# A change to a kernel

A Trainium2 kernel in raw Bass. Each change is traced through the code before it is run; then its result is given, and at the end why.

## The inputs

From the reference program:

~~~python
D_MODEL = 1024
BATCH = 1
SEQ = 1024
DEPTH = 1
CHUNK = 64
HEAD_DIM = 64
RWKV_WIDTH = D_MODEL // 2
RWKV_HEADS = RWKV_WIDTH // HEAD_DIM
ATTN_WIDTH = D_MODEL - RWKV_WIDTH
ATTN_HEADS = ATTN_WIDTH // HEAD_DIM
KV_HEADS = 2
GQA_GROUP = ATTN_HEADS // KV_HEADS
KV_WIDTH = KV_HEADS * HEAD_DIM
WINDOW = 128
WINDOW_CHUNKS = WINDOW // CHUNK
DECAY_LORA = 64
AAA_LORA = 64
GATE_LORA = 128
D_FF = -(-8 * D_MODEL // (3 * 256)) * 256
NORM_EPS = 1e-6
GN_EPS = 64e-5
L2_EPS = 1e-12
NEG_INF = -1e30
RWKV_IN_WIDTH = 3 * RWKV_WIDTH + DECAY_LORA + AAA_LORA + GATE_LORA
IN_WIDTH = RWKV_IN_WIDTH + ATTN_WIDTH + 2 * KV_WIDTH
kernel_name = "hybrid_rwkv7_swa_sink_alibi_block"
_drawn_inputs = setup_inputs
def setup_inputs(seed: int = 0) -> dict:
    key = jax.random.key(seed)
    ks = jax.random.split(key, 24)
    nrm = lambda k, shape, s: jax.random.normal(k, shape, jnp.float32) * s
    L = DEPTH
    return {
        "x": nrm(ks[0], (BATCH, SEQ, D_MODEL), 1.0),
        "norm_mix_g": 1.0 + nrm(ks[1], (L, D_MODEL), 0.02),
        "w_in": nrm(ks[2], (L, D_MODEL, IN_WIDTH), D_MODEL ** -0.5),
        "mu_shift": jax.random.uniform(ks[3], (L, RWKV_IN_WIDTH), jnp.float32),
        "w0": nrm(ks[4], (L, RWKV_WIDTH), 0.5),
        "w_up": nrm(ks[5], (L, DECAY_LORA, RWKV_WIDTH), DECAY_LORA ** -0.5),
        "a0": nrm(ks[6], (L, RWKV_WIDTH), 0.5),
        "a_up": nrm(ks[7], (L, AAA_LORA, RWKV_WIDTH), AAA_LORA ** -0.5),
        "g_up": nrm(ks[8], (L, GATE_LORA, RWKV_WIDTH), GATE_LORA ** -0.5),
        "k_k": 0.85 + nrm(ks[9], (L, RWKV_WIDTH), 0.05),
        "k_a": 1.0 + nrm(ks[10], (L, RWKV_WIDTH), 0.05),
        "r_k": nrm(ks[11], (L, RWKV_HEADS, HEAD_DIM), 0.1),
        "gn_g": 1.0 + nrm(ks[12], (L, RWKV_WIDTH), 0.02),
        "gn_b": nrm(ks[13], (L, RWKV_WIDTH), 0.02),
        "sinks": nrm(ks[14], (L, ATTN_HEADS), 1.0),
        "w_out": nrm(ks[15], (L, D_MODEL, D_MODEL), D_MODEL ** -0.5),
        "norm_ffn_g": 1.0 + nrm(ks[16], (L, D_MODEL), 0.02),
        "w_gate_up": nrm(ks[17], (L, D_MODEL, 2 * D_FF), D_MODEL ** -0.5),
        "w_down": nrm(ks[18], (L, D_FF, D_MODEL), D_FF ** -0.5),
        "norm_final_g": 1.0 + nrm(ks[19], (D_MODEL,), 0.02),
    }
def setup_inputs(seed=0):
    import zlib
    import numpy as np
    out = dict(_drawn_inputs(seed))
    spreads = {}
    factors = {'norm_mix_g': 3.053,
     'k_k': 36.311,
     'gn_g': 21.847,
     'gn_b': 21.98,
     'sinks': 25.272,
     'norm_ffn_g': 4.128,
     'norm_final_g': 8.056}
    for name, (base, spread) in spreads.items():
        noise = np.random.default_rng([zlib.crc32(name.encode()), seed]).standard_normal(out[name].shape)
        drawn = base * np.exp(spread * noise) if base else spread * noise
        out[name] = __import__('jax').numpy.asarray(drawn.astype(out[name].dtype))
    for name, factor in factors.items():
        out[name] = (out[name] * factor).astype(out[name].dtype)
    return out
~~~

## The kernel

This version passes the check below. Parts that the changes do not touch are left out, as marked.

~~~python
from contextlib import ExitStack
import numpy as np
import concourse.bass as bass
from concourse import mybir
ALU = mybir.AluOpType
ACT = mybir.ActivationFunctionType
AX_X = mybir.AxisListType.X
F32 = mybir.dt.float32
F32R = mybir.dt.float32r
U32 = mybir.dt.uint32
P = 128
T = 1024
D = 1024
NT = T // P
KD = D // P
# ... lines 16 to 22 left out
FF = 2816
HALF = 512
KF = FF // P // 2
CHUNKS = [(0, 4), (4, 8), (8, KF)]
# ... lines 27 to 63 left out
def hybrid_block(nc, x_t, par_in, w_in, w0, w_up, a_up, g_up, sinks, w_out, w_gate_up, w_down, norm_final_g,
                 consts, bias_in, out):
    root = ExitStack()
    def sem(name):
        return root.enter_context(nc.semaphore(name))
    BASE = (nc.sbuf_base + 31) // 32 * 32
    K = 1024
    def at(name, kb, shape, dt=F32):
        return nc.alloc_sbuf_tensor_at(name, shape, dt, offset=BASE + int(kb * K))
# ... lines 73 to 76 left out
    hb_dram = nc.dram_tensor("hid_scratch", (8, KF, P, HALF), F32, kind="Internal").ap()
    ws_dram = nc.dram_tensor("down_sums", (KD // 2, 4, P, KF * P), F32, kind="Internal").ap()
    d_i = nc.dram_tensor("inv_scratch", (2 * 64 * (16 * P + 16),), F32, kind="Internal").ap()
    with root:
        bank = [root.enter_context(nc.psum_tensor(f"bank{b}", [P, HALF], F32)) for b in range(8)]
        full = [sem(f"bank_full{b}") for b in range(8)]
        free = [sem(f"bank_free{b}") for b in range(8)]
        class Jobs:
# ... lines 85 to 108 left out
            def claim(self, pe, job, t):
                b = self.bank_of[job]
                pe.wait_ge(free[b], self.before(job, t))
                return bank[b]
            def done(self, mm, job):
                mm.then_inc(full[self.bank_of[job]], 1)
            def result(self, eng, job, t):
                b = self.bank_of[job]
                eng.wait_ge(full[b], self.before(job, t) + 1)
                return bank[b]
# ... lines 119 to 174 left out
        tm = at("tm", 112, [P, 2, HALF])
        vo = at("vo", 149.5, [P, W])
        st8 = at("st8", 148.5, [P, 10, H])
        snk = at("snk", 151.75, [P, H])
        mix = at("mix", 152, [P, 8, T])
        prod = at("prod", 184, [P, 2, HALF])
        sb = [at("scores0", 88, [P, H, BAND]), at("scores1", 197, [P, H, BAND]), at("scores2", 102, [P, H, BAND])]
        rnx = at("rnx", 116, [P, 2, 4, 2, HD])
        sgt0, einv0, ecs0 = at("sgt0", 197, [P, W]), at("einv0", 149.5, [P, NP, P]), small[:, 44:48]
        gT = vT
        KB = at("KB", 88, [P, H, 2, P])
        NB = [at("NB0", 128, [P, H, 2, P]), at("NB1", 96, [P, H, 2, P])]
        Ts1, Ts2 = at("Ts1", 104, [P, H, P]), at("Ts2", 108, [P, H, P])
        X, XT = at("X", 112, [P, H, P]), at("XT", 116, [P, H, P])
        ein, einv = at("ein", 120, [P, NP, P + 1]), at("einv", 123, [P, NP, P])
        bt, kt_, rs_, us_ = (at(n, kb, [P, W]) for n, kb in (("bt", 126), ("kt", 136), ("rs", 138), ("us", 140)))
        S, Sn = at("S", 142, [P, NP, P]), at("Sn", 144, [P, NP, P])
        oc, osq, on = at("oc", 146, [P, H, HD]), at("osq", 148, [P, H, HD]), at("on", 150, [P, H, HD])
        sgt, vtk = at("sgt", 188, [P, W]), at("vtk", 190, [P, W])
        sm = at("sm", 192, [P, 4, H])
        mean, var, rstd, expo = (sm[:, i, :] for i in range(4))
        ecs, ems, facs = (at(n, 192.25 + 0.125 * i, [P, NT, NP]) for i, n in enumerate(("ecs", "ems", "facs")))
        ar7 = at("ar7", 193, [P, 2, NP, P])
        LA, LV, LM, LY = (at(n, kb, [64, w]) for n, kb, w in (("LA", 203, 320), ("LV", 204.25, 320), ("LM", 205.5, 512),
                                                              ("LY", 192.75, 64)))
        lid = cst[0:64, C_LID:C_LID + 256]
        mhi, mlo = at("mhi", 8, [P, KD, T], F32R), at("mlo", 40, [P, KD, T], F32R)
        x1 = at("x1", 72, [P, KD, T])
        RING2 = 104
        x1hi, x1lo = at("x1hi", 128, [P, KD, T], F32R), at("x1lo", 160, [P, KD, T], F32R)
        xsq = at("xsq", 192, [P, 2, T])
        dg2 = at("dg2", 192, [P, NT, P])
        rsb2 = at("rsb2", 200, [P, T])
        rms2 = small[:, 48:56]
        sil = at("sil", 192, [P, T])
        hid = [at("hid0", 124, [P, T]), at("hid1", 196, [P, T])]
        gat = [at("gat0", 5.0625, [P, HALF]), at("gat1", 204, [P, HALF])]
        thi, tlo = at("thi", 8, [P, 4, 4, HALF], F32R), at("tlo", 40, [P, 4, 4, HALF], F32R)
        ahi, alo = at("ahi", 72, [P, 7, HALF], F32R), at("alo", 86, [P, 7, HALF], F32R)
        sum1, sum2 = at("sum1", 100, [P, HALF]), at("sum2", 102, [P, HALF])
        raw_a = at("raw_a", 104, [P, 4, HALF])
        strips = at("strips", 128, [P, 4, 2, HALF])
        strips_b = at("raw_b", 160, [P, 4, 2, HALF])
        raw_b = strips_b[:, :, 1, :]
        p1 = [strips[:, i, 1, :] for i in range(2)]
        p5, sum4 = (strips[:, i, 1, :] for i in (2, 3))
        wsum = at("wsum", 128, [P, 2, 4, HALF])
        rt = at("rt", 115.5, [P, 4, HALF])
        strips_c = at("land_e", 144, [P, 4, 2, HALF])
        hraw = at("hraw", 172, [P, KF, HALF])
        comb = [(at("ch0", 8, [P, KF, HALF], F32R), at("cl0", 40, [P, KF, HALF], F32R)),
                (at("ch1", 128, [P, KF, HALF], F32R), at("cl1", 150, [P, KF, HALF], F32R))]
        dw_raw = [at("dwr0", 104, [P, KF, P]), at("dwr1", 109.5, [P, KF, P])]
        dw_hi = [at("dwh0", 72, [P, KF, P], F32R), at("dwh1", 78, [P, KF, P], F32R)]
        dw_lo = [at("dwl0", 86, [P, KF, P], F32R), at("dwl1", 92, [P, KF, P], F32R)]
        q1 = [at(f"q1_{q}", kb, [P, HALF]) for q, kb in enumerate((100, 102, 84, 98))]
        def quarter(name, *kbs):
            return [at(f"{name}_{q}", kb, [P, HALF]) for q, kb in enumerate(kbs)]
        blocks = {(1, 0): quarter("c12", 30, 32, 34, 36), (1, 1): quarter("c22", 62, 64, 66, 68),
                  (0, 0): quarter("c11", 38, 70, 116, 118), (0, 1): quarter("c21", 120, 122, 124, 126)}
        res = [at("res0", 196, [P, HALF]), at("res1", 198, [P, HALF])]
# ... lines 236 to 242 stand in the diff
                self.raw = at(f"{tag}_raw", kb, [P, 2, KD, P])
                self.hi = at(f"{tag}_whi", kb + 8, [P, 2, KD, P], F32R)
                self.lo = at(f"{tag}_wlo", kb + 16, [P, 2, KD, P], F32R)
                self.landed = [sem(f"{tag}_landed{s}") for s in range(2)]
                self.hi_ready = sem(f"{tag}_hi")
                self.lo_ready = sem(f"{tag}_lo")
        class Layer:
            def __init__(self, ring, view, kt, turns, follows=None, banks=(0, 1, 2, 3), prev=None):
                self.first = follows.n if follows else 0
                self.ring, self.view, self.kt, self.t0, self.n = ring, view, kt, ring.turns - self.first, self.first + turns
                ring.turns += turns
                self.J = Jobs([(f"{s}{h}", banks[2 * s + h]) for s in range(2) for h in range(2)])
                self.J.end(turns)
                self.J.start = [n - self.first * per for n, per in zip(self.J.start, self.J.per)]
                self.follows, self.prev = follows, prev
            def load(self, sp, s, turn, tile, rows=0, first=False):
                if not first:
                    sp.wait_ge(self.ring.lo_ready, 2 * turn + (2 * self.t0 + s - 1))
                sp.dma_start(self.ring.raw[:, s, 0:self.kt, :],
                             self.view[bass.ds(tile, 1), :, rows:rows + self.kt, :].rearrange("o p k c -> (o p) k c")
                             ).then_inc(self.ring.landed[s], 16)
            def split_hi(self, act, s, turn, first=False):
                act.wait_ge(self.ring.landed[s], 16 * turn + (16 * self.t0 + 16))
                if isinstance(turn, int) and turn == self.first and self.follows is not None:
                    self.follows.J.result(act, f"{s}1", turn - 1)
                elif isinstance(turn, int) and turn == 0 and self.prev is not None:
                    self.prev.J.result(act, f"{s}1", self.prev.n - 1)
                elif not first:
                    act.wait_ge(full[self.J.bank_of[f"{s}1"]], self.J.before(f"{s}1", turn))
                act.activation(self.ring.hi[:, s, 0:self.kt, :], self.ring.raw[:, s, 0:self.kt, :], ACT.Copy
                               ).then_inc(self.ring.hi_ready, 1)
            def split_lo(self, dve, s, turn):
                dve.wait_ge(self.ring.hi_ready, 2 * turn + (2 * self.t0 + s + 1))
                dve.tensor_tensor(self.ring.lo[:, s, 0:self.kt, :], self.ring.raw[:, s, 0:self.kt, :],
                                  self.ring.hi[:, s, 0:self.kt, :].bitcast(F32), ALU.subtract
                                  ).then_inc(self.ring.lo_ready, 1)
            def products(self, pe, s, turn, ahi, alo, ready=None, after=None):
                for half in range(2):
                    self.half(pe, s, half, turn, ahi, alo, ready if half == 0 else None)
                    if after is not None:
                        after(half)
            def half(self, pe, s, half, turn, ahi, alo, ready=None):
                pe.wait_ge(self.ring.lo_ready, 2 * turn + (2 * self.t0 + s + 1))
                o = self.J.claim(pe, f"{s}{half}", turn)
                c = slice(half * HALF, half * HALF + HALF)
                n, i = 3 * self.kt, 0
                for k in range(self.kt):
                    if ready is not None:
                        ready(k)
                    for wpart, apart in ((self.ring.hi, ahi), (self.ring.hi, alo), (self.ring.lo, ahi)):
                        mm = pe.matmul(o[:, :], wpart[:, s, k, :], apart[:, k, c], start=i == 0, stop=i == n - 1)
                        i += 1
                self.J.done(mm, f"{s}{half}")
            def some(self, pe, s, half, turn, ahi, alo, ks, low, high, ready):
                if low == 0:
                    pe.wait_ge(self.ring.lo_ready, 2 * turn + (2 * self.t0 + s + 1))
                    self.J.claim(pe, f"{s}{half}", turn)
                c = slice(half * HALF, half * HALF + HALF)
                for n in range(low, high):
                    if s == half == 0:
                        ready(n)
                    for i, (wpart, apart) in enumerate(((self.ring.hi, ahi), (self.ring.hi, alo), (self.ring.lo, ahi))):
                        mm = pe.matmul(bank[self.J.bank_of[f"{s}{half}"]][:, :], wpart[:, s, ks[n], :], apart[:, ks[n], c],
# ... lines 306 to 334 left out
        def stage1_sync(sp):
            for k in range(KD):
                sp.dma_start(xin[:, k, :], x_t[:, k, :]).then_inc(s_x[k], 16)
                if k == 0:
                    sp.dma_start(par[:, :], par_in).then_inc(s_par, 16)
                    for s in range(2):
                        IN0.load(sp, s, 0, s, first=True)
            sp.dma_start(cst[:, :], consts).then_inc(s_cst, 16)
        def stage1_scalar(act):
# ... lines 344 to 363 left out
            for k in range(KD):
                if k >= 4:
                    act.wait_ge(s_acc1, max(1, k - 4))
                act.activation(xsq0[:, k % 4, :], xin[:, k, :], ACT.Square).then_inc(s_sqk, 1)
# ... lines 368 to 370 left out
            ins = act.activation(small[:, 8:16], b[:, 0:NT], ACT.Sqrt, bias=small[:, 32:33], scale=1.0 / D)
            JR.read(ins, "col")
        def stage1_tensor(pe):
            def ready(k):
                pe.wait_ge(s_hl, k + 1)
            def part(s, k):
                for half in range(2):
                    c = slice(half * HALF, half * HALF + HALF)
                    b = IN0.J.claim(pe, f"{s}{half}", 0) if k == 0 else bank[2 * s + half]
# ... lines 380 to 413 left out
        def stage1_vector(dve):
# ... lines 415 to 436 left out
            for k in range(1, KD):
# ... lines 438 to 440 left out
                dve.tensor_tensor(rsb[:, :], xsq0[:, 0, :] if k == 1 else rsb[:, :], xsq0[:, k % 4, :], ALU.add
# ... lines 442 to 480 left out
        def down_sums(pool):
            for n, (q, (k0, k1)) in enumerate(SUMS):
                w11, w12, w21, w22 = (wsum[:, n % 2, i, 0:(k1 - k0) * P] for i in range(4))
                pool.wait_ge(s_raw[n % 2], 32 * (n // 2) + 32)
                pool.tensor_tensor(w22, w21, w22, ALU.add).then_inc(s_sums, 1)
# ... lines 486 to 536 left out
        def stage2_scalar(act):
# ... lines 538 to 542 left out
            def squares(p):
                if p:
                    act.wait_ge(s_ssp, p)
                act.activation(sq[:, :], kT[:, p, :], ACT.Square, scale=par[:, R_KK + p:R_KK + p + 1]).then_inc(s_sqr, 1)
# ... lines 547 to 579 left out
        def stage2_vector(dve):
            order = steps.on(dve)
            order(dve.memset(praw[:, :, 0:4], 0.0))
# ... lines 583 to 590 left out
            def shift(s, turn, dst, mu, layer=IN):
# ... lines 592 to 596 left out
                order(dve.tensor_tensor(pdif[:, :], praw[:, s, 3:3 + T], praw[:, s, 4:4 + T], ALU.subtract))
                dve.scalar_tensor_tensor(dst, pdif[:, :], mu, praw[:, s, 4:4 + T], ALU.mult, ALU.add
# ... lines 599 to 602 left out
            for i, layer in enumerate((IN0, IN1)):
                order.tile(i, 2)
# ... lines 605 to 608 left out
            with dve.Fori(2, nsh - 1) as i:
                order.tile(i, 2)
# ... lines 611 to 613 left out
            order.leave(nsh - 1)
# ... lines 615 to 618 left out
            order(dve.memset(vpad[:, 0:HD], 0.0))
            order(dve.memset(vpad[:, HD + T:], 0.0))
# ... lines 621 to 635 left out
            def decay(*tiles):
                for n in tiles:
# ... lines 638 to 640 left out
                    VT.read(dve.tensor_tensor(sgo[:, n % 2, :], b[:, :], w0b[:, :], ALU.add), f"sg{n}")
# ... lines 642 to 652 left out
            order(dve.tensor_scalar(omka, par[:, R_KA:R_KA + NP], -1.0, 1.0, ALU.mult, ALU.add))
# ... lines 654 to 656 left out
        def stage2_tensor(pe):
# ... lines 658 to 666 left out
            def sums(p):
# ... lines 668 to 670 left out
                for t in range(NT):
                    mm = pe.matmul(bank[7][:, 8 * t + 2 * p:8 * t + 2 * p + 2], sq[:, t * P:(t + 1) * P],
# ... lines 673 to 706 left out
        class Plan:
            def __init__(self, order):
                self.at, count = {}, list(Jobs.base)
                for job, t, b in order:
# ... lines 711 to 713 left out
            def claim(self, pe, job, t):
                b, n = self.at[job, t]
                pe.wait_ge(free[b], n)
                return bank[b]
            def done(self, mm, job, t):
                mm.then_inc(full[self.at[job, t][0]], 1)
            def result(self, eng, job, t):
                b, n = self.at[job, t]
                eng.wait_ge(full[b], n + 1)
                return bank[b]
            def bank(self, job, t):
                return bank[self.at[job, t][0]]
# ... lines 726 to 770 left out
        def stage3_tensor(pe):
# ... lines 772 to 799 left out
            def body(t, live, prep, ahead):
# ... lines 801 to 814 left out
                def values(p):
# ... lines 816 to 818 left out
                    for e in range(2):
                        for j in range(2):
                            mm = pe.matmul(bank[6][HD * e:HD * e + HD, p * P:(p + 1) * P],
# ... lines 822 to 866 left out
        def stage3_scalar(act):
# ... lines 868 to 888 left out
            def body(t, live, prep, ahead):
                n = t + 1
                def exps(*hs):
# ... lines 892 to 894 left out
                    for h in hs:
# ... lines 896 to 898 left out
                        act.activation(sb[n % 3][:, h, :], sb[n % 3][:, h, :], ACT.Exp, bias=st8[:, k + 1, h:h + 1],
                                       accum_out=st8[:, k + 3, h:h + 1]).then_inc(s_pe, 1)
# ... lines 901 to 917 left out
                if live:
                    p, c = unit(t)
                    act.wait_ge(s_gm, t + 1)
                    A.read(act.activation(vT[:, p, c], bank[7][:, :], ACT.Copy, scale=par[:, R_GG + p:R_GG + p + 1]), "g", t)
# ... lines 922 to 943 left out
        def stage3_vector(dve):
            order = steps.on(dve)
# ... lines 946 to 950 left out
            def body(t, live, prep, ahead):
                n, m = t + 1, t + 2
                p, c = unit(n)
                if live:
# ... lines 955 to 957 left out
                    order(dve.tensor_tensor(st8[:, k, :], st8[:, k, :], st8[:, k - 1, :], ALU.add))
# ... lines 959 to 964 left out
                if prep:
# ... lines 966 to 970 left out
                    order(dve.tensor_tensor(kT[:, p, c], kT[:, p, c], tm[:, n % 2, :], ALU.mult))
# ... lines 972 to 975 left out
                if ahead:
# ... lines 977 to 982 left out
                    for q in range(NP):
                        b = A.result(dve, f"sc{q}", m)
                        for i in range(2):
                            h = 4 * (q // 2) + q % 2 + 2 * i
                            ins = dve.tensor_tensor_reduce(sc[:, h, c0:BAND], b[:, i * BAND + c0:(i + 1) * BAND],
                                                           bias[:, h, c0:BAND], HD ** -0.5, snk[:, h:h + 1], ALU.add, ALU.max,
# ... lines 989 to 992 left out
                if prep:
                    order(dve.scalar_tensor_tensor(ab[:, p, c], kkn[:, p, c], -1.0, ab[:, p, c], ALU.mult, ALU.mult))
# ... lines 995 to 998 left out
                    dve.scalar_tensor_tensor(mix[:, p, c], mix[:, p, c], par[:, R_GB + p:R_GB + p + 1], b[:, :],
                                             ALU.add, ALU.mult).then_inc(s_gm, 1)
# ... lines 1001 to 1151 left out
        def cleared(pool, first, end):
# ... lines 1153 to 1156 left out
            for n, (m, value) in enumerate(((expo, -0.5), (NB[0][:, :, :, :], 0.0), (S[:, :, :], 0.0),
                                            (NB[1][:, :, :, :], 0.0), (Ts1[:, :, :], 0.0), (KB[:, :, :, :], 0.0),
                                            (Ts2[:, :, :], 0.0), (Sn[:, :, :], 0.0))):
                if first <= n < end:
# ... lines 1161 to 1165 left out
        def stage5_gpsimd(pool):
            cleared(pool, 5, 8)
            pool.wait_ge(s_z5, 8)
            for t in range(NT):
                pool.wait_ge(s_var, t + 1)
                pool.sem_inc(s_seen, 1)
                pool.tensor_scalar(rstd, var, 1.0 / HD, GN_EPS, ALU.mult, ALU.add).then_inc(s_rstd, 1)
# ... lines 1173 to 1306 left out
        def stage5_scalar(act):
# ... lines 1308 to 1318 left out
            for t in range(NT):
# ... lines 1320 to 1330 left out
                act.activation(rs_[low, :], bank[0][low, :], ACT.Copy).then_inc(s_rlow, 1)
                act.wait_ge(s_u, t + 1)
                act.activation(us_[low, :], bank[2][low, :], ACT.Copy).then_inc(s_ulow, 1)
# ... lines 1334 to 1337 left out
                if last:
                    for s in range(2):
                        OUT.split_hi(act, s, 0, first=True)
# ... lines 1341 to 1347 left out
                act.activation(osq[:, :, :], oc[:, :, :], ACT.Square).then_inc(s_osq, 1)
                if t + 1 < NT - 1:
                    tokens(t + 1)
        def stage5_vector(dve):
            order = steps.on(dve)
# ... lines 1353 to 1362 left out
            def updates(n, t):
                for g in range(2):
                    b = C.result(dve, f"y{n}{g}", t).rearrange("p (h n) -> p h n", h=4)
                    v = halves(XT[:, 4 * g:4 * g + 4, :], n, 1)
                    C.read(dve.tensor_tensor(v, halves(b, n, 1), v, ALU.add), f"y{n}{g}", t)
            def lanes(t):
# ... lines 1369 to 1382 left out
                def square(start, w):
                    return LY[:, start:start + w * w].rearrange("p (k j) -> p k j", k=w)
# ... lines 1385 to 1387 left out
                order(dve.tensor_tensor(LV[:, 0:n], LA[:, 0:n], lid, ALU.add))
                order(dve.tensor_tensor(diag(LV, 2, 17), diag(LV, 2, 17), two, ALU.add))
                order(dve.tensor_tensor(two_b, diag(LA, 1, 1), diag(LV, 19, 16), ALU.mult))
                for k in range(2):
                    v = diag(LV, 3, 1)[:, :, 0]
                    order(dve.tensor_tensor(v, v, two_b[:, :, k], ALU.add))
                for w, count in ((4, 2), (8, 1)):
# ... lines 1395 to 1398 left out
                    order(ins)
                    order(dve.tensor_reduce(LY[:, 0:count * w * w],
                                            LM[:, 0:count * w ** 3].rearrange("p (i k) -> p i k", k=w), AX_X, ALU.add))
                    for o, cu, sq_ in at_:
                        ins = dve.tensor_tensor(cube(cu, w), left(block(LV, o, w), w), right(square(sq_, w), w), ALU.mult)
                    order(ins)
                    for o, cu, sq_ in at_:
                        ins = dve.tensor_reduce(block(LV, o + w, w), cube(cu, w), AX_X, ALU.add)
                    order(ins)
                rows = LM.rearrange("p (i a j) -> p a i j", a=2, j=BLK)
                order(dve.tensor_copy(rows[:, 0, :, :], LV[:, 0:n].rearrange("p (i j) -> p i j", i=BLK)))
# ... lines 1410 to 1414 left out
            def outputs(t):
# ... lines 1416 to 1420 left out
                dve.tensor_tensor(mix[:, 0:NP, tok(t)], oc[:, :, :].rearrange("p (a b) n -> p a (b n)", a=NP),
                                  mix[:, 0:NP, tok(t)], ALU.add).then_inc(s_mix, 1)
# ... lines 1423 to 1432 left out
            for t in range(NT):
# ... lines 1434 to 1454 left out
                if not last:
# ... lines 1456 to 1458 left out
                    for e in range(2):
                        r = slice(HD * e, HD * e + HD)
                        ins = dve.tensor_tensor(Sn[r, :, r], b[r, :].rearrange("p (a n) -> p a n", a=NP)[:, :, r],
                                                S[r, :, r], ALU.add)
# ... lines 1463 to 1467 left out
                order(dve.tensor_reduce(mean, o, AX_X, ALU.add))
                order(dve.tensor_scalar(mean, mean, 1.0 / HD, None, ALU.mult))
# ... lines 1470 to 1476 left out
                dve.tensor_reduce(var, osq[:, :, :], AX_X, ALU.add).then_inc(s_var, 1)
# ... lines 1478 to 1503 left out
        def stage6_sync(sp):
# ... lines 1505 to 1507 left out
            for s in range(2):
                OUT.load(sp, s, 0, s, first=True)
# ... lines 1510 to 1543 left out
        def stage6_scalar(act):
# ... lines 1545 to 1551 left out
            for k in range(KD):
# ... lines 1553 to 1558 left out
                act.activation(xsq[:, k % 2, :], x1[:, k, :], ACT.Square).then_inc(s_xsq, 1)
# ... lines 1560 to 1566 left out
            N2.read(act.activation(rms2, b[:, 0:NT], ACT.Sqrt, bias=small[:, 32:33], scale=1.0 / D), "col")
# ... lines 1568 to 1570 left out
        def stage6_vector(dve):
            for n in range(4, KD):
                mix_low(dve, n)
            def add_squares(k):
# ... lines 1575 to 1577 left out
                dve.tensor_tensor(rsb2[:, :], xsq[:, 0, :] if k == 1 else rsb2[:, :], xsq[:, k % 2, :], ALU.add
                                  ).then_inc(s_acc, 1)
            for k in range(KD):
# ... lines 1581 to 1584 left out
                for half in range(2):
                    b = OUT.J.result(dve, f"{s}{half}", turn)
                    v = x1[:, k, half * HALF:(half + 1) * HALF]
                    OUT.J.read(dve.tensor_tensor(v, b[:, :], v, ALU.add), f"{s}{half}")
# ... lines 1589 to 1612 left out
        s_raw, s_sums, s_ahi, s_alo, s_part = [sem("s7_raw0"), sem("s7_raw1")], sem("s7_sums"), sem("s7_ahi"), sem(
# ... lines 1614 to 1622 left out
        gu_order, slot, place, parts = [], {}, {}, {}
        for i, j in enumerate(("p1", "p6", "p5", "p2", "p7", "p3", "p4")):
            slot[j] = i
        def count_products():
# ... lines 1627 to 1632 left out
            for c, q in enumerate(q for q in run if q[0] in ("p1", "p6", "p5", "p7")):
                parts[q] = c
# ... lines 1635 to 1639 left out
        TURN = ("p1", "p6", "p7", "p5", "p3", "p2", "p4")
# ... lines 1641 to 1644 left out
        D2 = Plan([("p1", q, 4 + q) for q in range(4)] + [("y", q, q) for q in range(4)] + [("z", q, 4 + q) for q in range(4)]
# ... lines 1646 to 1654 left out
        def product_done(eng, j, n):
            if (j, n) in parts:
                eng.wait_ge(s_part, parts[j, n] + 1)
# ... lines 1658 to 1669 left out
        def load_weights(sp, m):
            j, q = TURN[m // 4], m % 4
# ... lines 1672 to 1675 left out
            else:
                o, k = {"p1": (2 * q, 0), "p2": (2 * q, KF), "p4": (2 * q + 1, KF)}[j]
                src = w_down[o, :, k:k + KF, :]
            sp.dma_start(dw_raw[m % 2][:, :, :], src).then_inc(ring2.landed[m % 2], 16)
        def load_hidden(sp, j, c, dst):
            k0, k1 = CHUNKS[c]
            sp.dma_start(dst, hb_dram[HB[TURN[j]], k0:k1, :, :].rearrange("k p n -> p k n")).then_inc(s_hland[c], 16)
        def unit_done(eng, m):
            j, q = TURN[m // 4], m % 4
            if j in PART2:
                eng.wait_ge(s_part, len(parts) + PART2[j] + q + 1)
            else:
                D2.result(eng, CHAIN2[j], q)
# ... lines 1689 to 1720 left out
        def stage7_sync(sp):
# ... lines 1722 to 1729 left out
            def spill(f):
                sp.wait_ge(s_hida, f + 1)
                sp.wait_ge(s_hidb, f + 1)
                dst = hb_dram[0:8:7, f, :, :] if f < KF else hb_dram[1:3, f - KF, :, :]
# ... lines 1734 to 1749 left out
            for n in range(PAIRS):
# ... lines 1751 to 1758 left out
                k = n + 1 - KF
                if k >= 0:
                    keep_sums(k)
                if 0 <= k + 1 < KF:
# ... lines 1763 to 1773 left out
            sp.wait_ge(s_tst, 16 * (KF - 1))
# ... lines 1775 to 1777 left out
            keep_sums(KF - 1)
            sp.wait_ge(s_tst, 16 * KF)
            load_hidden(sp, 1, 2, hraw[:, 8:KF, :])
        def stage7_gpsimd(pool):
            for n in range(PAIRS):
# ... lines 1783 to 1788 left out
                pool.tensor_tensor(sum1[:, :], r[:, 2, :], r[:, 3, :], ALU.add).then_inc(s_sums, 1)
# ... lines 1790 to 1796 left out
        def stage7_scalar(act):
# ... lines 1798 to 1823 left out
            def keep_p1(n):
# ... lines 1825 to 1827 left out
                act.activation(p1[n % 2], V.bank("X", n)[:, :], ACT.Copy).then_inc(s_p1, 1)
# ... lines 1829 to 1831 left out
            for n in range(PAIRS):
# ... lines 1833 to 1838 left out
                act.activation(p5, V.bank("Z", n)[:, :], ACT.Copy).then_inc(s_p5, 1)
# ... lines 1840 to 1860 left out
        def stage7_vector(dve):
# ... lines 1862 to 1885 left out
            def first_sums(f):
                k = f - KF
# ... lines 1888 to 1892 left out
            def second_sums(f):
                k = f - KF
# ... lines 1895 to 1913 left out
            for n in range(PAIRS):
                f, more = n + PLAIN, n + 1 < PAIRS
                h = hid_of(f)
                x, y, z = (V.bank(name, n)[:, :] for name in ("X", "Y", "Z"))
# ... lines 1918 to 1920 left out
                dve.tensor_tensor(gat[1][:, :], y, p1[n % 2], ALU.add).then_inc(s_u2, 1)
# ... lines 1922 to 1924 left out
                if f - 1 >= KF:
# ... lines 1926 to 1932 left out
                if more:
                    low("p5", n + 1)
                    if f - 1 >= KF:
# ... lines 1936 to 1941 left out
                dve.tensor_tensor(h[:, highs], y, p1[n % 2], ALU.add).then_inc(s_u3, 1)
# ... lines 1943 to 1946 left out
                dve.tensor_tensor(h[:, highs], h[:, highs], p5, ALU.add).then_inc(s_c22, 1)
# ... lines 1948 to 1951 left out
                V.read(dve.tensor_tensor(gat[1][:, :], z, gat[1][:, :], ALU.add), "Z", n)
# ... lines 1953 to 1961 left out
                product_done(dve, "p4", n)
                V.read(dve.tensor_tensor(h[:, lows], y, p1[n % 2], ALU.add), "Y", n)
                dve.wait_ge(s_sil, 2 * f + 2)
                dve.wait_ge(s_c22, n + 1)
                dve.tensor_tensor(h[:, highs], h[:, highs], sil[:, highs], ALU.mult).then_inc(s_hidb, 1)
                V.emptied(dve, "Y", n)
                dve.tensor_tensor(h[:, lows], h[:, lows], sil[:, lows], ALU.mult).then_inc(s_hida, 1)
                if n + 2 < PAIRS:
                    low("p1", n + 2)
                elif not more:
                    weights_low(dve, 1)
                    first_sums(f)
                    second_sums(f)
        def stage7_tensor(pe):
            GUC.products_late(pe, 0, x1hi, x1lo, lambda k: pe.wait_ge(s_x1lo, k + 1), norm2_tensor(pe))
            for s in range(2):
                GUC.products(pe, s, 1, x1hi, x1lo)
            early, late = slice(0, HALF), slice(HALF, T)
            half_of = {"p1": (x1hi[:, 0:4, early], x1lo[:, 0:4, early]), "p2": (x1hi[:, 4:8, early], x1lo[:, 4:8, early]),
                       "p3": (x1hi[:, 4:8, late], x1lo[:, 4:8, late])}
            for i, j in enumerate(("p6", "p5", "p7", "p4")):
                half_of[j] = thi[:, i, :, :], tlo[:, i, :, :]
            def product(j, n):
                pe.wait_ge(s_alo, place[j, n] + 1)
                name = CHAIN[j]
                b, opens = V.bank(name, n), j in ("p1", "p6", "p5")
                if opens:
                    V.claim(pe, name, n)
                else:
                    pe.wait_ge({"p2": s_p1, "p7": s_u2, "p3": s_p5, "p4": s_u3}[j], n + 1)
                whi, wlo = (m[:, slot[j], :].rearrange("p (k c) -> p k c", k=4) for m in (ahi, alo))
                bhi, blo = half_of[j]
                for k in range(4):
                    for i, (w, m) in enumerate(((whi, bhi), (whi, blo), (wlo, bhi))):
                        mm = pe.matmul(b[:, :], w[:, k, :], m[:, k, :], start=opens and k == 0 and i == 0,
                                       stop=not (j, n) in parts and k == 3 and i == 2, skip_group_check=True)
                if (j, n) in parts:
                    mm.then_inc(s_part, 1)
                else:
                    V.done(mm, name, n)
            pe.wait_ge(s_tlo, 4)
            product("p1", 0)
            for n in range(PAIRS):
                product("p6", n)
                product("p5", n)
                product("p2", n)
                product("p7", n)
                product("p3", n)
                if n + 1 < PAIRS:
                    product("p1", n + 1)
                product("p4", n)
        s_gf, s_sq8, s_sum, s_rms, s_inv, s_fa, s_fb, s_out = (
            sem(f"s8_{n}") for n in ("gain", "sq", "sum", "rms", "inv", "fin_a", "fin_b", "out"))
        UNITS = [(4, NT), (0, 2), (2, 4)]
        def side(t, g):
            return fin[:, t, :].rearrange("p (a b c) -> p a b c", b=2, c=P)[:, :, g, :]
        def gain(g):
            return gfin.rearrange("p (a b c) -> p a b c", b=2, c=P)[:, :, g, :]
        def tiles(ap):
            return ap.rearrange("p (a c) -> p a c", c=P)
        def by_tokens(pe, half, g, first=0, end=4):
            pe.wait_ge(s_added, {(1, 1): 4, (1, 0): 8, (0, 0): 12, (0, 1): 12 + end}[half, g])
            for n in range(4):
                b = D2.bank(f"f{half}{g}", n) if first else D2.claim(pe, f"f{half}{g}", n)
                for q in range(first, end):
# ... lines 2027 to 2032 stand in the diff
                if i >= 2:
                    sp.wait_ge(s_added, i - 1)
                sp.dma_start(res[i % 2][:, :], x_dram[:, 2 * q + o, half * HALF:(half + 1) * HALF]).then_inc(s_res[i % 2], 16)
            for m in range(2, 4 * len(TURN)):
                j, q = m // 4, m % 4
                if m + 2 < 4 * len(TURN):
                    load_weights(sp, m + 2)
                jj, c = (j + 1, 2) if q == 0 else (j + 2, q - 2)
                if c >= 0 and 2 <= jj < len(TURN):
                    sp.wait_ge(s_cl, 3 * jj - 3 + c + 1)
                    load_hidden(sp, jj, c, landed(jj, c))
                if m == 10:
                    spilled(sp, FF // P - 1)
                    residual(0)
                    residual(1)
                elif m >= 14:
                    residual(m - 12)
                if m == 24:
                    sp.wait_ge(s_cl, 3 * len(TURN))
                    sp.dma_start(gfin[:, :], norm_final_g.unsqueeze(0).to_broadcast([P, D])).then_inc(s_gf, 16)
            for i, t in enumerate((4, 5, 6, 7, 0, 1, 2, 3)):
                sp.wait_ge(s_fa, i + 1)
                if t >= 4:
                    sp.wait_ge(s_pg, 4 * NT + i + 1)
                else:
                    sp.wait_ge(s_fb, t + 1)
                sp.dma_start(out[0, t * P:(t + 1) * P, :], fin[:, t, :]).then_inc(s_out, 16)
            sp.wait_ge(s_out, 16 * NT)
        def stage8_gpsimd(pool):
            pool.wait_ge(s_inv, 1)
            for n in range(4):
                t = 4 + n
                D2.emptied(pool, "f11", n)
                pool.tensor_scalar(side(t, 1), side(t, 1), st[:, 3, t:t + 1], None, ALU.mult).then_inc(s_pg, 1)
        def stage8_tensor(pe):
            for m in range(4 * len(TURN)):
                j, q = m // 4, m % 4
                name = TURN[j]
                chain, opens = CHAIN2[name], name in ("p1", "p6", "p5", "p2")
                hi, lo = comb[j % 2]
                pe.wait_ge(ring2.lo_ready, W0 + m + 1)
                if opens:
                    D2.claim(pe, chain, q)
                else:
                    pe.wait_ge(s_pread, {"p7": 0, "p4": 4, "p3": 8}[name] + q + 1)
                b = D2.bank(chain, q)
# ... lines 2079 to 2085 stand in the diff
                                       stop=name not in PART2 and k == KF - 1 and i == 2, skip_group_check=True)
                if name in PART2:
                    mm.then_inc(s_part, 1)
                else:
                    D2.done(mm, chain, q)
                if 24 <= m < 27:
                    by_tokens(pe, *((1, 0), (1, 1), (0, 0))[m - 24])
            by_tokens(pe, 0, 1, 3, 4)
        def stage8_scalar(act):
            def square(half, g, n):
# ... lines 2096 to 2101 stand in the diff
                act.wait_ge(s_sum, u + 1)
                act.activation(st[:, 2, c], st[:, 2, c], ACT.Sqrt, bias=small[:, 32:33], scale=1.0 / D).then_inc(s_rms, 1)
            def first_columns(u):
                act.wait_ge(s_inv, u + 1)
                for t in range(*UNITS[u]):
                    act.activation(side(t, 0), tiles(xo[:, t, :]), ACT.Copy, scale=st[:, 3, t:t + 1]).then_inc(s_fa, 1)
            for m in range(4 * len(TURN)):
                j, q = m // 4, m % 4
                if 1 <= m < 4 * len(TURN) - 1:
                    weights_high(act, m + 1)
                if q and j + 1 < len(TURN):
                    hidden_high(act, j + 1, q - 1)
                if j == 0:
                    b = D2.result(act, "p1", q)
                    D2.read(act.activation(q1[q][:, :], b[:, :], ACT.Copy), "p1", q)
                if m >= 25:
                    for n in range(4):
                        square(*((1, 0), (1, 1), (0, 0))[m - 25], n)
                if m == 26:
# ... lines 2121 to 2130 stand in the diff
        def stage8_vector(dve):
            order = steps.on(dve)
            def scale_of(half):
                return rsb2[:, half * HALF:(half + 1) * HALF]
            def final(c, half, i):
                order(dve.tensor_tensor(c, c, scale_of(half), ALU.mult))
                dve.wait_ge(s_res[i % 2], 16 * (i // 2) + 16)
                dve.tensor_tensor(c, c, res[i % 2][:, :], ALU.add).then_inc(s_added, 1)
            def combine(m):
                name, q = TURN[m // 4], m % 4
                a = q1[q][:, :]
                c12, c22, c11, c21 = (blocks[k][q][:, :] for k in ((1, 0), (1, 1), (0, 0), (0, 1)))
                if name == "p1":
                    return
                unit_done(dve, m)
                b = D2.bank(CHAIN2[name], q)[:, :]
                if name == "p6":
                    D2.emptied(dve, "p1", q)
                    dve.tensor_tensor(c12, b, a, ALU.add).then_inc(s_pread, 1)
                elif name == "p7":
                    dve.tensor_tensor(c22, b, a, ALU.add).then_inc(s_pread, 1)
                elif name == "p5":
                    dve.wait_ge(s_pread, 4 + q + 1)
                    dve.tensor_tensor(c22, b, c22, ALU.add).then_inc(s_pread, 1)
                    dve.wait_ge(s_pread, 8 + q + 1)
                    final(c22, 1, q)
                elif name == "p3":
                    D2.read(dve.tensor_tensor(c12, b, c12, ALU.add), "z", q)
                    D2.emptied(dve, "z", q)
                    final(c12, 1, 4 + q)
                elif name == "p2":
                    if q == 0:
                        dve.wait_ge(s_tst, 16 * KF)
                    D2.read(dve.tensor_tensor(c11, b, a, ALU.add), "x", q)
                    D2.emptied(dve, "x", q)
                    final(c11, 0, 8 + q)
                elif q < 3:
                    if q == 0:
                        spilled(dve, FF // P - 2)
                    order(dve.tensor_tensor(c21, b, a, ALU.add))
                    final(c21, 0, 12 + q)
                else:
                    order(dve.tensor_tensor(c21, b, scale_of(0), ALU.mult))
                    dve.tensor_tensor(c21, c21, a, ALU.add).then_inc(s_added, 1)
            def gained(half, g):
                dve.wait_ge(s_gf, 16)
                for n in range(4):
                    t = 4 * half + n
                    b = D2.result(dve, f"f{half}{g}", n)
                    dve.wait_ge(s_sq8, {(1, 0): 0, (1, 1): 4, (0, 0): 8}[half, g] + n + 1)
                    D2.read(dve.tensor_tensor(side(t, 1) if g else tiles(xo[:, t, :]), tiles(b), gain(g), ALU.mult),
# ... lines 2182 to 2188 stand in the diff
                dve.wait_ge(s_rms, u + 1)
                dve.reciprocal(st[:, 3, c], st[:, 2, c]).then_inc(s_inv, 1)
                dve.wait_ge(s_inv, u + 1)
            def last_columns(t):
                b = D2.result(dve, "f01", t)
                dve.scalar_tensor_tensor(side(t, 1), tiles(b), st[:, 3, t:t + 1], gain(1), ALU.mult, ALU.mult
                                         ).then_inc(s_fb, 1)
            for m in range(4 * len(TURN)):
                j, q = m // 4, m % 4
                if 1 <= m < 4 * len(TURN) - 1:
                    weights_low(dve, m + 1)
                if q and j + 1 < len(TURN):
                    hidden_low(dve, j + 1, q - 1)
                if m >= 25:
                    gained(*((1, 0), (1, 1), (0, 0))[m - 25])
                if m == 26:
                    total(0)
                    inverse(0)
                if m == 27:
                    a = q1[3][:, :]
                    order(dve.tensor_tensor(a, a, scale_of(0), ALU.mult))
# ... lines 2210 to 2215 stand in the diff
            total(2)
            last_columns(1)
            inverse(2)
            last_columns(2)
            last_columns(3)
        with nc.Block() as block:
            @block.sync
            def _(sp):
                for stage in (stage1_sync, stage2_sync, stage3_sync, stage5_sync, stage6_sync, stage7_sync, stage8_sync):
                    stage(sp)
            @block.gpsimd
            def _(pool):
                for stage in (stage2_gpsimd, stage3_gpsimd, stage5_gpsimd, stage7_gpsimd, stage8_gpsimd):
                    stage(pool)
            @block.tensor
            def _(pe):
                for stage in (stage1_tensor, stage2_tensor, stage3_tensor, stage5_tensor, stage6_tensor, stage7_tensor,
                              stage8_tensor):
                    stage(pe)
            @block.scalar
            def _(act):
                for stage in (stage1_scalar, stage2_scalar, stage3_scalar, stage5_scalar, stage6_scalar, stage7_scalar,
                              stage8_scalar):
                    stage(act)
            @block.vector
            def _(dve):
                for stage in (stage1_vector, stage2_vector, stage3_vector, stage5_vector, stage6_vector, stage7_vector,
                              stage8_vector):
                    stage(dve)
def by_tiles(w):
    rows, cols = w.shape
    return np.ascontiguousarray(w.reshape(rows // P, P, cols // P, P).transpose(2, 1, 0, 3))
def packed(inputs):
    a = {name: np.asarray(v) for name, v in inputs.items()}
    rows = [a[n][0].reshape(-1, P) for n in ("mu_shift", "a0", "k_k", "k_a", "r_k", "gn_g", "gn_b", "norm_mix_g",
                                             "norm_ffn_g")]
    given = {"x_t": np.ascontiguousarray(a["x"][0].reshape(T, KD, P).transpose(2, 1, 0)),
             "par": np.ascontiguousarray(np.concatenate(rows).T)}
    for n in ("w_in", "w0", "w_up", "a_up", "g_up", "sinks", "w_out", "w_gate_up", "w_down", "norm_final_g"):
        tiled = n in ("w_in", "w_out", "w_gate_up", "w_down")
        given[n] = by_tiles(a[n][0]) if tiled else np.ascontiguousarray(a[n])
    return given
def kernel(**inputs):
    import concourse.bacc as bacc
    from concourse.bass_utils import run_bass_kernel_spmd
    nc = bacc.Bacc("TRN2", target_bir_lowering=False, num_devices=1)
    arrays, args = {}, []
    given = packed(inputs)
    given.update(consts=constants(), alibi=alibi())
    for name, a in given.items():
        arrays[f"in_{name}"] = a
        args.append(nc.dram_tensor(f"in_{name}", a.shape, mybir.dt.from_np(a.dtype), kind="ExternalInput").ap())
    args.append(nc.dram_tensor("out_0", (1, T, D), F32, kind="ExternalOutput").ap())
    hybrid_block(nc, *args)
    r = run_bass_kernel_spmd(nc, [arrays], core_ids=[0])
    return r.results[0]["out_0"]
~~~

## The check

Each version is built for the chip and then run in the instruction-level simulator with its race detector on. The run must end, and the outputs must be finite and agree with the reference within bounds. A version can fail by a data race, a semaphore race, a deadlock, NaN or inf, wrong values, a read of memory that it has not written, or a refusal by the build. The simulator fills memory that was never written with NaN and refuses most reads of bytes that still belong to an earlier tile.

## Change 1, to the kernel above

~~~diff
--- before.py
+++ after.py
@@ -236,7 +236,7 @@
         fin = at("fin", 128, [P, NT, D])
         xo = at("xo", 160, [P, NT, HALF])
         gfin = at("gfin", 176, [P, D])
-        st = at("st", 180, [P, 4, NT])
+        st = at("st", 180, [P, 5, NT])
         class Ring:
             def __init__(self, tag, kb):
                 self.turns = 0
@@ -2027,6 +2027,8 @@
                     mm = pe.transpose(b[:, q * P:(q + 1) * P], blocks[half, g][q][:, n * P:(n + 1) * P], ident)
                 if end == 4:
                     D2.done(mm, f"f{half}{g}", n)
+                else:
+                    mm.then_inc(s_part, 1)
         def stage8_sync(sp):
             def residual(i):
                 q, (o, half) = i % 4, ((1, 1), (0, 1), (0, 0), (1, 0))[i // 4]
@@ -2079,7 +2081,7 @@
                 for k in range(KF):
                     if q == 0 and k % 4 == 0:
                         pe.wait_ge(s_cl, 3 * j + k // 4 + 1)
-                    if m == 4 * len(TURN) - 1 and k == KF - 2:
+                    if m == 4 * len(TURN) - 1 and k == 7:
                         by_tokens(pe, 0, 1, 0, 3)
                     for i, (w, a) in enumerate(((dw_hi, hi), (dw_hi, lo), (dw_lo, hi))):
                         mm = pe.matmul(b[:, :], w[m % 2][:, k, :], a[:, k, :], start=opens and k == 0 and i == 0,
@@ -2096,6 +2098,14 @@
                 t = 4 * half + n
                 b = D2.result(act, f"f{half}{g}", n)
                 act.activation(fin[:, t, g * HALF:(g + 1) * HALF], b[:, :], ACT.Square, accum_out=st[:, g, t:t + 1]
+                               ).then_inc(s_sq8, 1)
+            def square_three(n):
+                act.wait_ge(s_part, len(parts) + 12 + n + 1)
+                act.activation(fin[:, n, HALF:HALF + 3 * P], D2.bank("f01", n)[:, 0:3 * P], ACT.Square,
+                               accum_out=st[:, 4, n:n + 1]).then_inc(s_sq8, 1)
+            def square_last(n):
+                b = D2.result(act, "f01", n)
+                act.activation(fin[:, n, HALF + 3 * P:D], b[:, 3 * P:HALF], ACT.Square, accum_out=st[:, 1, n:n + 1]
                                ).then_inc(s_sq8, 1)
             def root(u):
                 c = slice(*UNITS[u])
@@ -2121,10 +2131,12 @@
                     root(0)
                 if m == 27:
                     first_columns(0)
+                    for n in range(4):
+                        square_three(n)
             for n in range(3):
-                square(0, 1, n)
+                square_last(n)
             root(1)
-            square(0, 1, 3)
+            square_last(3)
             first_columns(1)
             root(2)
             first_columns(2)
@@ -2182,7 +2194,7 @@
                             f"f{half}{g}", n)
             def total(u):
                 t0, t1 = UNITS[u]
-                dve.wait_ge(s_sq8, (8, 14, 16)[u])
+                dve.wait_ge(s_sq8, (8, 18, 20)[u])
                 dve.tensor_tensor(st[:, 2, t0:t1], st[:, 0, t0:t1], st[:, 1, t0:t1], ALU.add).then_inc(s_sum, 1)
             def inverse(u):
                 c = slice(*UNITS[u])
@@ -2210,6 +2222,8 @@
                     dve.wait_ge(s_res[1], 16 * 7 + 16)
                     order(dve.tensor_tensor(a, a, res[1][:, :], ALU.add))
                 combine(m)
+            dve.wait_ge(s_sq8, 16)
+            order(dve.tensor_tensor(st[:, 0, 0:4], st[:, 0, 0:4], st[:, 4, 0:4], ALU.add))
             total(1)
             inverse(1)
             last_columns(0)
~~~

### Trace

1. Diff hunks in order.
- `st` grows from `[P, 4, NT]` to `[P, 5, NT]` at 180 KiB: 128 to 160 bytes per partition.
- `by_tokens` with `end != 4` now puts `mm.then_inc(s_part, 1)` on the last transpose of each `n`.
- The partial call `by_tokens(pe, 0, 1, 0, 3)` moves from `k == KF - 2` (9) to `k == 7` in unit m = 27.
- New `square_three(n)` reads columns 0:384 of the bank of `f01` n, writes `fin[:, n, 512:896]` and accumulates into `st[:, 4, n]`. New `square_last(n)` reads columns 384:512, writes `fin[:, n, 896:1024]` and accumulates into `st[:, 1, n]`.
- The scalar queue runs four `square_three` after `first_columns(0)`; `square_last` replaces `square(0, 1, n)`.
- `total` thresholds change from (8, 14, 16) to (8, 18, 20).
- The vector queue gains `wait_ge(s_sq8, 16)` and `st[:, 0, 0:4] += st[:, 4, 0:4]`.

2. Space for `st`. `gfin` is 4 KiB at 176 and ends at 180. `st` now spans 180 KiB to 180 KiB + 160 bytes. The older occupant is `hraw` (172 to 194), whose row k = 4 starts at 180; the original 128 bytes lay on the same row. The new row is written only inside m = 27, later than the first squares that write rows 0 and 1. No newer tile starts between 180 and 184, so this growth takes nothing live in the printed lines.

3. Does the `s_part` target match? `square_three` waits for `len(parts) + 12 + n + 1`. Stage 7 gives `len(parts)`. In stage 8, `name in PART2` increments. The definition of `PART2` is left out, but the chains show which products do not end one: p6 and p7 are read before p4 continues, and p5 before p3, through `s_pread`. Three products of four units give 12. All are issued before m = 27, and TensorE completes matmuls in program order, so value 13 means `f01` n = 0 has its three blocks, and 16 means n = 3 has them. Earlier waits want at most `len(parts) + 12`. Only TensorE increments it.

4. Can the move to k = 7 block? The call waits `s_added >= 12 + 3 = 15`. That count comes from `final(c21, 0, 12 + q)` for q = 2, done by `combine(26)` on VectorE, which needs m = 26's product, already issued. Before it `gained(1, 1)`, `total(0)` and `inverse(0)` need transposes issued before m = 26 and the squares at ScalarE's m = 26. None needs m = 27. The claims of the `f01` banks are in the same queue position relative to other jobs; nothing between k = 7 and k = 9 frees a bank. No cycle appears.

5. `s_sq8` by hand. m = 25: 1 to 4. m = 26: 5 to 8. m = 27: `square(0, 0, n)` 9 to 12, then `square_three` 13 to 16. After the loop: `square_last(0..2)` 17 to 19 and `square_last(3)` 20. `gained(0, 0)` waits 9 to 12. `total(1)` covers tokens 0 and 1 and needs 18, which is exact. `total(2)` needs 20, exact. The new wait at 16 covers every `st[:, 4, n]`. All increments come from one strict-FIFO engine.

6. Values. `st[:, 0]` receives the squares of `f00`; adding row 4 (blocks 0 to 2 of `f01`) and then row 1 (block 3) gives the same sum as before. The addition is passed to `order`, used elsewhere for dependent vector steps, before `total(1)` reads row 0. The body of `steps` is left out. Rows 0 and 4 of tokens 0 to 3 have no other writer then.

7. `fin` scratch. `fin[:, n, 512:896]` for n = 0..3 lies in 128 to 144 KiB, inside `ch1`. j = 6 uses `comb[0]`, so `ch1` was last read by m = 23, and the `s_part` value observed comes from m = 27. Later, `first_columns(1)` writes blocks 4 and 6 of tokens 0 and 1 after `s_inv >= 2`, which follows `s_sq8 >= 18`. `last_columns` follows the same chain. These reuses are ordered.

8. Which accesses to the `f01` banks now overlap? Formerly the partial transposes were read by nobody until `D2.done`. Now ScalarE reads columns 0:384 of a bank after the first three blocks, while TensorE still owes block 3 in columns 384:512 of that same bank on all 128 partitions. The write is in `by_tokens(pe, 0, 1, 3, 4)`. With `first = 3` it takes `D2.bank`, not `D2.claim`; its only wait is `s_added >= 16`.

9. Does `s_added >= 16` imply that `square_three` has finished? The sixteenth increment is `dve.tensor_tensor(c21, c21, a, ALU.add)` in `combine(27)`. Before that VectorE at m = 27 runs `gained(0, 0)`, which asks `s_sq8` for at most 12, the `a` scaling with `s_res[1]`, and `unit_done`, which asks for TensorE's product 27. `dve.wait_ge(s_sq8, 16)` stands after `combine(m)` and so after the increment. TensorE itself has no wait on `s_sq8` here. No path leads from `square_three` to the last transposes.

10. Could another path order them? Between `square(0, 0, 3)` and the `square_three` calls ScalarE has four `first_columns(0)` activations, which signal only `s_fa`, awaited by the output DMAs. TensorE meanwhile has four k steps of three matmuls, then waits only for VectorE. Nothing makes TensorE wait for ScalarE's `square_three` reads.

11. Are disjoint columns enough? The Trainium skill's PSUM page says a TensorE write and a ScalarE read on one bank and quadrant collide even at disjoint columns, raise `PSUM_COLLISION`, and give mostly wrong reader data. Its rule is to guard by bank, not address. The surrounding code does so: `gained` waits for the matching `s_sq8` before reading a bank that ScalarE merely reads. Here the bank of `f01` 3, for example, may be written at 384:512 while `square_three(3)` reads 0:384.

12. Remaining accesses. `square_last(n)` waits for `D2.result`, which follows that bank's own last transpose. `last_columns(0)` follows 18 and `last_columns(2)` follows 20, so VectorE and ScalarE reads of one bank stay apart. The p4 accumulation in bank 3 cannot share a bank with `f01`, since the partial transposes already ran within that product.

13. Weighing. Counts, sums, space and scratch reuse hold. The unordered pair is the `square_three` read against the q = 3 transpose write in the same PSUM bank. It rests on missing ordering, so a detector that checks banks meets it whatever the schedule. The remaining doubt is a detector working by bytes alone, for which the columns are disjoint. The forecast is a data race by PSUM bank conflict.

Verdict before the run: it fails with a data race (chance of passing: 20 in 100).

### Result

The version failed with a data race.

~~~text
PsumBankConflict: PSUM bank conflict (core 0): PE WRITE(bank4) and the earlier Activation READ(bank4) both use PSUM bank 4, partitions 0-31, and nothing orders them: the earlier instruction is Activation instruction #748 and engine PE is only synchronized with Activation instructions through #743.
Prior Instruction I-9552 : ACT Activation wait:S[s7_part]>=93 out=[dt.float32@fin_174_set+512:[[8192, 128], [1, 384]], dt.float32@st_177_set+32:[[40, 128], [1, 1]]] in=[dt.float32@bank4_set:[[512, 128], [1, 384]], 0, 1, 0] func=ActivationFunctionType.Square  update:S[s8_sq]++1
Current Instruction I-7869 :  PE Matmult wait:S[s7_added]>=16 out=[dt.float32@bank4_set+384:[[512, 128], [1, 128]]] in=[dt.float32@cst_49_set:[[1288, 128], [1, 128]], dt.float32@c21_3_171_set:[[512, 128], [1, 128]]] start_tensor_calc=True stop_tensor_calc=True is_transpose=True tile_size=(128, 128) tile_position=(0, 0)  update:S[bank_full4]++1
~~~

## Trying a fix

Steps 8 to 11 found this: PE's write at bank4+384 waits only on `s_added` 16, and nothing puts it after Activation #748, `square_three(0)`. A repair can make each last transpose wait for that bank's `s_sq8` value, 13 to 16; `by_tokens` with `first` set is the place.

~~~diff
--- before.py
+++ after.py
@@ -2023,4 +2023,6 @@
             pe.wait_ge(s_added, {(1, 1): 4, (1, 0): 8, (0, 0): 12, (0, 1): 12 + end}[half, g])
             for n in range(4):
+                if first:
+                    pe.wait_ge(s_sq8, 12 + n + 1)
                 b = D2.bank(f"f{half}{g}", n) if first else D2.claim(pe, f"f{half}{g}", n)
                 for q in range(first, end):
~~~

Twelve squares precede `square_three(0)`, so 13 + n is the count after `square_three(n)`, and every bank's last write follows its read. The four reads need only the partial transposes, already issued, and `s_inv` 1, so no cycle forms. Later squares wait for `D2.result`, so the thresholds 18 and 20 stay right. The remaining risk is a second fault that the first one hid, in scratch reuse or numeric bounds, and looks small. Chance of passing: 90 in 100.

The patched version passed the check.

The pass confirms that the four added waits order each last transpose behind the `square_three` read of its bank, without a deadlock, and that no second fault shows in the simulator; the patched version was not run on a chip. The patch cures the fault. It gives up only the freedom to write a bank's last block while ScalarE still reads that bank; the early squares and `k == 7` stay.

## Why change 1 failed

The deciding rule is in the Trainium skill's PSUM page: engines must be ordered by bank and quadrant, even at disjoint columns. The earlier kernel squared each `f01` bank only through `D2.result`, after its final transpose. That page reports wrong reader data and an error when the accesses coincide on the chip. Nothing in the failing version prevents that; actual overlap was not run.

The trace in hindsight. The forecast was right, by the real cause. Steps 8 to 11 decided it and hold. The message's gap between #743 and #748 agrees with the four `first_columns(0)` instructions of step 10.

Step 3 inferred the twelve stage 8 increments from the printed `s_pread` chains, since `PART2` is left out; the printed 93 fits a `len(parts)` of 80. Step 12's remark on bank 3 rested on a partly unseen plan. The doubt in step 13, a detector working by bytes alone, is settled: the check works by bank and partitions. The patched version keeps the thresholds 18 and 20 and the `k == 7` placement, so the counts of steps 4 and 5 stand in the simulator.

To carry over. When a change lets one engine read part of a PSUM bank before another engine has finished writing other columns of it, look for a wait from that read back to the remaining write, since disjoint columns of one bank and quadrant still collide.
